# A change to a kernel

A Trainium2 kernel in Tile. Each change is traced through the code before it is run; then its result is given, and at the end why.

## The inputs

From the reference program:

~~~python
D_MODEL = 1024
BATCH = 1
SEQ = 256
DEPTH = 2
GRID_W = 64
CTX_LEN = 256
CHUNK = 128
EPS = 1e-6
ROPE_THETA = 10000.0
N_MOD = 9
A_WIDTH = D_MODEL // 2
A_GROUPS = 8
A_GROUP_DIM = A_WIDTH // A_GROUPS
ATT_HEADS = 8
ATT_KV_HEADS = 2
ATT_GROUP = ATT_HEADS // ATT_KV_HEADS
ATT_HEAD_DIM = (D_MODEL // 2) // ATT_HEADS
ATT_Q = ATT_HEADS * ATT_HEAD_DIM
ATT_KV = ATT_KV_HEADS * ATT_HEAD_DIM
EVEN_IN = 2 * A_WIDTH + ATT_Q + 2 * ATT_KV
EVEN_CAT = A_WIDTH + ATT_Q
ML_HEADS = 8
ML_QK_DIM = (D_MODEL // 2) // ML_HEADS
ML_V_DIM = D_MODEL // ML_HEADS
ML_QK = ML_HEADS * ML_QK_DIM
ML_V = ML_HEADS * ML_V_DIM
CONV_WIDTH = 3
ODD_IN = 2 * ML_QK + 2 * ML_V + 4 * ML_HEADS
FFN_HIDDEN = ((8 * D_MODEL // 3 + 127) // 128) * 128
N_EVEN = (DEPTH + 1) // 2
N_ODD = DEPTH // 2
kernel_name = "hybrid_gmlp_gqa_mlstm_dit_trunk"
_drawn_inputs = setup_inputs
def setup_inputs(seed: int = 0) -> dict:
    key = jax.random.key(seed)
    ks = jax.random.split(key, 24)
    def nrm(k, shape, scale=1.0):
        return jax.random.normal(k, shape, jnp.float32) * scale
    d, f = D_MODEL, FFN_HIDDEN
    gi = nrm(ks[18], (N_ODD, 2, ML_HEADS), 0.1)
    gf = jnp.linspace(3.0, 6.0, ML_HEADS, dtype=jnp.float32) + nrm(ks[19], (N_ODD, 2, ML_HEADS), 0.1)
    ml_gate_b = jnp.stack([gi[:, 0], gf[:, 0], gi[:, 1], gf[:, 1]], axis=1).reshape(N_ODD, 4 * ML_HEADS)
    return {
        "x": nrm(ks[0], (BATCH, SEQ, d)),
        "c": nrm(ks[1], (BATCH, d)),
        "ctx": nrm(ks[2], (BATCH, CTX_LEN, d)),
        "c_ctx": nrm(ks[3], (d,)),
        "mod_w": nrm(ks[4], (DEPTH, d, N_MOD * d), 0.5 * d ** -0.5),
        "mod_b": nrm(ks[5], (DEPTH, N_MOD * d), 0.1),
        "norm_g": 1.0 + nrm(ks[6], (DEPTH, 3, d), 0.1),
        "ffn_w13": nrm(ks[7], (DEPTH, 2, d, 2 * f), d ** -0.5),
        "ffn_w2": nrm(ks[8], (DEPTH, 2, f, d), f ** -0.5),
        "ab_w_in": nrm(ks[9], (N_EVEN, d, EVEN_IN), d ** -0.5),
        "ab_gate_norm_g": 1.0 + nrm(ks[10], (N_EVEN, A_WIDTH), 0.1),
        "ab_spatial_w": nrm(ks[11], (N_EVEN, A_GROUPS, CHUNK, CHUNK), CHUNK ** -0.5),
        "ab_spatial_b": 1.0 + nrm(ks[12], (N_EVEN, A_GROUPS, CHUNK), 0.1),
        "ab_q_norm_g": 1.0 + nrm(ks[13], (N_EVEN, ATT_HEAD_DIM), 0.1),
        "ab_k_norm_g": 1.0 + nrm(ks[14], (N_EVEN, ATT_HEAD_DIM), 0.1),
        "ab_w_out": nrm(ks[15], (N_EVEN, EVEN_CAT, d), EVEN_CAT ** -0.5),
        "ml_w_in": nrm(ks[16], (N_ODD, d, ODD_IN), d ** -0.5),
        "ml_conv_w": nrm(ks[17], (N_ODD, CONV_WIDTH, 2 * ML_QK), CONV_WIDTH ** -0.5),
        "ml_gate_b": ml_gate_b,
        "ml_out_norm_g": 1.0 + nrm(ks[20], (N_ODD, ML_V), 0.1),
        "ml_w_out": nrm(ks[21], (N_ODD, ML_V, d), ML_V ** -0.5),
        "final_norm_g": 1.0 + nrm(ks[22], (d,), 0.1),
    }
def setup_inputs(seed=0):
    import zlib
    import numpy as np
    out = dict(_drawn_inputs(seed))
    spreads = {}
    factors = {'ab_gate_norm_g': 3.298,
     'ab_spatial_b': 3.44,
     'ab_q_norm_g': 8.0,
     'ab_k_norm_g': 8.0,
     'ml_out_norm_g': 3.347}
    for name, (base, spread) in spreads.items():
        noise = np.random.default_rng([zlib.crc32(name.encode()), seed]).standard_normal(out[name].shape)
        drawn = base * np.exp(spread * noise) if base else spread * noise
        out[name] = jnp.asarray(drawn.astype(out[name].dtype))
    for name, factor in factors.items():
        out[name] = (out[name] * factor).astype(out[name].dtype)
    return out
~~~

## The kernel

This version passes the check below. Parts that the changes do not touch are left out, as marked.

~~~python
from contextlib import ExitStack, nullcontext
import concourse.bass as bass
import concourse.tile as tile
from concourse import mybir
from concourse.masks import make_identity
from concourse._compat import with_exitstack
F32 = mybir.dt.float32
F32R = mybir.dt.float32r
AF = mybir.ActivationFunctionType
ALU = mybir.AluOpType
AX = mybir.AxisListType
PSUM = bass.MemoryType.PSUM
P = 128
D = 1024
KD = D // P
T = 512
HT = 256
FH = 2816
KF = FH // P
EPS = 1e-6
# ... lines 21 to 26 stand in the diff
ONDVE = (((0, 6), (0, 7), (0, 8)), ((1, 0), (1, 1), (1, 2)), ((1, 6), (1, 7), (1, 8)))
STEPS = (
    ("D", "D", "D", "DV", "DVV", "VV", "VV", "V", "VVV", "VV", "VV", "VV", "V"),
    ("V", "V", "V", "VV", "V", "VD", "V", "VD", "VD"),
)
LATROUND = (1, 10)
MIXDIRECT = {1: (10, 11), 4: (12, 13), 7: (14, 15)}
ODDDIRECT = (10, 14, 18)
SOFF = 2
# ... lines 36 to 73 left out
):
# ... lines 75 to 79 left out
    const = ctx.enter_context(tc.tile_pool(name="const", bufs=1))
    zp = ctx.enter_context(tc.tile_pool(name="zp", bufs=1))
    rawp = ctx.enter_context(tc.tile_pool(name="rawp", bufs=4))
# ... lines 83 to 90 left out
    def wraw(src, k0, nk, c0, ncol, p=None):
        raw = (p or rawp).tile([P, 2048], F32, tag="raw", name="raw", bufs=7 if p else 4)
        v = raw[:, : nk * ncol].rearrange("p (k c) -> p k c", c=ncol)
        nc.sync.dma_start(
            out=v,
# ... lines 96 to 105 stand in the diff
    def mm3(ps, ah, al, bh, bl, start, stop):
        pe.matmul(ps, ah, bh, start=start, stop=False)
        pe.matmul(ps, ah, bl, start=False, stop=False)
        pe.matmul(ps, al, bh, start=False, stop=stop)
    def tr(out_ps, in_sb, n=P):
        pe.transpose(out_ps, in_sb, ident[:n, :n])
    def rstd_of(dst, src, scale):
        n = dst.shape[-1]
        dve.tensor_scalar(dst, src, scale, EPS, op0=ALU.mult, op1=ALU.add)
        pool.tensor_tensor(dst, dst, mhalf[: dst.shape[0], :n], op=ALU.pow)
    ident = const.tile([P, P], F32, name="ident")
    make_identity(nc, ident)
# ... lines 118 to 125 left out
    xin = xstack.enter_context(tc.tile_pool(name="xin", bufs=4))
# ... lines 127 to 132 left out
    def load_mod(k):
        raw = xin.tile([P, KD, 2, P], F32, tag="raw", name="mod0", bufs=7)
        for v in range(2):
            nc.sync.dma_start(
                out=raw[:, :, v],
                in_=mod_w[0][:, v * D + k * P : v * D + (k + 1) * P].rearrange("(k p) c -> p k c", p=P),
            )
        return raw
# ... lines 141 to 151 left out
    for l in range(2):
        br = xin.tile([72, P], F32, tag="brows", name="brows", bufs=2)
        nc.sync.dma_start(out=br, in_=mod_b[l].rearrange("(r p) -> r p", p=P))
        brs.append(br)
# ... lines 156 to 159 left out
    def token_tile(t):
        xt = xts[t]
        sq = xin.tile([P, D], F32, tag="raw", name="sq", bufs=7)
# ... lines 163 to 173 left out
        ps = abank("c_ps")
# ... lines 175 to 180 left out
    convw = cols[:, 56:80].rearrange("p (j r) -> p j r", j=3)
# ... lines 182 to 184 left out
        ps = abank("cols_ps")
# ... lines 186 to 191 left out
    def mod_round(k, raw):
        ps = abank("mod_ps")
        for i in range(4):
            for j in range(4):
                kh, v = j // 2, j % 2
                pe.matmul(
                    ps[32 * j : 32 * (j + 1), :P],
                    s_flat[:, 4 * (kh * 4 + i) + SOFF : 4 * (kh * 4 + i) + SOFF + 32],
                    raw[:, kh * 4 + i, v, :],
# ... lines 201 to 205 left out
    def mod_out(k, ps):
# ... lines 207 to 212 left out
        bb = modb[:, 0, k : 2 * KD : KD].unsqueeze(2).to_broadcast([P, 2, 2])
        dve.tensor_tensor(part, pv[:, 0], bb, op=ALU.add)
        dve.tensor_tensor(modT[0][:, k : 2 * KD : KD, :], pv[:, 1], part, op=ALU.add)
    group = {}
    hidp = [None]
    mraw, macc = [None], [None]
    def mod_load(l, r, kh):
        if mraw[0] is None:
            with tc.high_priority(offset=RAWLEAD):
                return wraw(mod_w[l], 4 * kh, 4, r * 512, 512)
        raw = mraw[0]().rearrange("p (k c) -> p k c", c=512)
        nc.sync.dma_start(
            out=raw,
            in_=mod_w[l][512 * kh : 512 * (kh + 1), r * 512 : (r + 1) * 512].rearrange("(k p) c -> p k c", p=P),
        )
        return raw
    def mod_round_dve(l, r):
        nv = 1 if (l, r) >= LATROUND else 2
        r0, n = next((a, b - a) for a, b in GROUPS[l] if a <= r < b)
        m = r - r0
        acc = macc[0](m, nv)
        for kh in range(2):
            raw = mod_load(l, r, kh)
            for k in range(4):
                for v in range(nv):
                    s1 = s_st[:, 4 * kh + k, SOFF + v : SOFF + v + 1]
                    if kh == 0 and k == 0:
                        dve.tensor_scalar(acc[v], raw[:, k], s1, None, op0=ALU.mult)
                    else:
                        dve.scalar_tensor_tensor(acc[v], raw[:, k], s1, acc[v], op0=ALU.mult, op1=ALU.add)
# ... lines 243 to 246 left out
        ps = group["ps"]
        with tc.high_priority(offset=GROUPED) if mraw[0] is None else nullcontext():
# ... lines 249 to 277 left out
    def mod_direct(l, rounds, halves=1):
        n = len(rounds)
        ps = abank("mdir_ps")
        for m, r in enumerate(rounds):
            for kh in range(2):
                raw = mod_load(l, r, kh)
                for j in range(4):
                    c0 = 4 * (4 * kh + j) + SOFF - 2 * m
# ... lines 286 to 322 left out
    def stats_from(acc, half):
        part, last = acc["sum"], acc["last"][half]
        st = abank("st_ps")
        for t in range(2):
            c0 = half * HT + t * P
# ... lines 328 to 341 left out
    def spread(rs):
        bc = abank("bc_ps")
        for t in range(2):
            dg = tmp.tile([P, P], F32, tag="diag", name="diag")
            dve.tensor_scalar(dg, ident, rs[:, t : t + 1], None, op0=ALU.mult)
            pe.matmul(bc[:, t * P : (t + 1) * P], ones, dg, start=True, stop=True)
        return bc
    def norm_z(l, i, half, bc, A, ks, z):
        B = mvec(l, 3 * i)
        sl = slice(half * HT, (half + 1) * HT)
        for k in ks:
# ... lines 353 to 357 left out
            if half == 1 and zctx[0] is not None:
                act.activation(zctx[0][:, k], t, AF.Identity, bias=B[:, k, half : half + 1])
            dve.scalar_tensor_tensor(
# ... lines 361 to 364 left out
                op0=ALU.add,
# ... lines 366 to 368 left out
    def norm_A(A, l, i, ks):
        n = ks.stop - ks.start
        nv = 1 if (l, 2 * (3 * i + 1)) >= LATROUND else 2
        dve.scalar_tensor_tensor(
            A[:, ks, :nv],
            mvec(l, 3 * i + 1)[:, ks, :nv],
            1.0,
            ng[:, l, i, ks].unsqueeze(2).to_broadcast([P, n, nv]),
            op0=ALU.add,
            op1=ALU.mult,
        )
    def new_A(l, i):
        A = tmp.tile([P, KD, 2], F32, tag="normA", name="normA")
        norm_A(A, l, i, slice(0, KD))
        return A
    def resid(acc, d, ps, c0, n, gate):
        for half in range(2):
            a, b = max(c0, half * HT), min(c0 + n, (half + 1) * HT)
            if a >= b:
                continue
            dve.scalar_tensor_tensor(
                hT[:, d, a:b],
                ps[:, a - c0 : b - c0],
# ... lines 392 to 394 left out
                op1=ALU.add,
            )
        if acc is None:
            return
        part = acc["sum"]
        if d == 0:
            act.activation(part[:, c0 : c0 + n], hT[:, d, c0 : c0 + n], AF.Square)
        elif d < KD - 1:
            sq = tmp.tile([P, T], F32, tag="sil", name="sq", bufs=NSIL)
            act.activation(sq[:, :n], hT[:, d, c0 : c0 + n], AF.Square)
            dve.tensor_tensor(part[:, c0 : c0 + n], part[:, c0 : c0 + n], sq[:, :n], op=ALU.add)
        else:
            sq = tmp.tile([P, HT], F32, tag="sil", name="sqlast", bufs=NSIL)
            act.activation(sq[:, :n], hT[:, d, c0 : c0 + n], AF.Square)
            acc["last"][c0 // HT] = sq
    def new_acc():
        return {"sum": tmp.tile([P, T], F32, tag="acc", name="acc", bufs=1), "last": {}}
    class Next:
# ... lines 413 to 415 left out
        def prep(self):
            if self.z is None:
                self.z = new_z(T if self.halves == 2 else T + 2)
                self.A = new_A(self.l, self.i)
        def feature(self, d):
            if self.halves == 2:
                return
            if self.z is None:
                self.prep()
                B = mvec(self.l, 3 * self.i)[:, :, 0:1].to_broadcast([P, KD, 2])
# ... lines 426 to 433 left out
        def half(self, acc, half):
# ... lines 435 to 440 left out
            def scale():
# ... lines 442 to 446 left out
            pend.extend([stats, scale])
    class Final:
# ... lines 449 to 451 left out
        def feature(self, d):
            if self.hg is None:
# ... lines 454 to 462 left out
        def finish(self, acc):
            rs = rstd(stats_from(acc, 0))
            self.turn(1)
            for hf in range(2):
                for t in range(2):
                    o = self.ot[:, hf * 2 + t, :512]
                    if t == 0:
                        act.activation(o, self.ps[hf, t], AF.Copy, scale=rs[:, t : t + 1])
                    else:
                        dve.tensor_scalar(o, self.ps[hf, t], rs[:, t : t + 1], None, op0=ALU.mult)
                    nc.sync.dma_start(out=out[0, t * P : (t + 1) * P, hf * 512 : (hf + 1) * 512], in_=o)
    def ffn(l, i, z, N, parts, nxt, first=None, raw=None, final=None):
        acc = new_acc()
        work = (s for r in (16, 17) for s in mod_round_dve(l, r))
# ... lines 477 to 483 stand in the diff
                sil = tmp.tile([P, T], F32, tag="sil", name="sil", bufs=NSIL)
                act.activation(sil[:, :N], pg[:, :N], AF.Silu)
                dve.tensor_tensor(sil[:, :N], sil[:, :N], pu[:, :N], op=ALU.mult)
                act.copy(hh[:, f], sil[:, :N])
                dve.tensor_tensor(hl[:, f], sil[:, :N], hh[:, f].bitcast(F32), op=ALU.subtract)
            def hidden_raw(f, pg, pu):
                col = hp.tile([P, 2], F32, tag="col", name="col", bufs=2)
                gu = hp.tile([P, 2, HT], F32, tag="gu", name="gu", bufs=2)
                for n, ps in enumerate((pg, pu)):
                    dve.tensor_copy(col[:, n : n + 1], ps[:, HT : HT + 1])
                    dve.tensor_tensor(gu[:, n], ps[:, :HT], raw.bc, op=ALU.mult)
                sil = tmp.tile([P, T], F32, tag="sil", name="sil", bufs=NSIL)
                act.activation(sil[:, :HT], gu[:, 0], AF.Silu, bias=col[:, 0:1])
                dve.scalar_tensor_tensor(sil[:, :HT], gu[:, 1], col[:, 1:2], sil[:, :HT], op0=ALU.add, op1=ALU.mult)
                act.copy(hh[:, f], sil[:, :HT])
                dve.tensor_tensor(hl[:, f], sil[:, :HT], hh[:, f].bitcast(F32), op=ALU.subtract)
            for cc in range(KF // 2):
                if cc == 0 and first is not None:
# ... lines 502 to 504 left out
                if cc == 1 and first is not None:
# ... lines 506 to 510 left out
                if cc == 0:
                    ws = [wsplit(r[:, :, j * P : (j + 1) * P], KD, P) for j in range(2) for r in (rg, ru)]
                    pss = [bank() for _ in range(4)]
                    if raw is not None:
# ... lines 515 to 517 left out
                        for n, (a, k) in enumerate(order):
                            if n in RAWPOKES:
                                poke()
                            mm3(
                                pss[a][:, : HT + 2], ws[a][0][:, k], ws[a][1][:, k],
# ... lines 523 to 527 left out
                    for n, (c0, c1) in enumerate(parts):
# ... lines 529 to 533 left out
                        for a, k in order:
                            if a == 0 and k in POKES:
                                poke()
                            mm3(
                                pss[a][:, c0:c1], ws[a][0][:, k], ws[a][1][:, k],
                                z[0][:, k, c0:c1], z[1][:, k, c0:c1], k == 0, k == KD - 1,
# ... lines 540 to 542 left out
                else:
                    for j in range(2):
                        if cc == 1 and j == 0 and first is not None:
                            continue
                        pss = []
                        for r in (rg, ru):
                            wh, wl = wsplit(r[:, :, j * P : (j + 1) * P], KD, P)
                            ps = abank("ps") if raw is not None and cc == 1 else bank()
                            for k in range(KD):
                                mm3(ps[:, :N], wh[:, k], wl[:, k], z[0][:, k, :N], z[1][:, k, :N], k == 0, k == KD - 1)
                            pss.append(ps)
# ... lines 554 to 558 left out
            for dp in range(KD // 2):
                last = dp == KD // 2 - 1
                for half, (c0, c1) in enumerate([(0, HT), (HT, T)] if last and N == T else [(0, N)]):
                    pss = [bank() for _ in range(2)]
                    for k0, nk in ((0, 8), (8, 7), (15, 7)):
                        if final is not None and last and k0 == 15:
                            final.turn(0)
                        r = wraw(w2[l, i], k0, nk, dp * 256, 256)
                        for j in range(2):
                            wh, wl = wsplit(r[:, :, j * P : (j + 1) * P], nk, P)
                            for k in range(nk):
# ... lines 570 to 572 left out
                                mm3(
                                    pss[j][:, c0:c1], wh[:, k], wl[:, k],
                                    hh[:, kk, c0:c1], hl[:, kk, c0:c1], kk == 0, kk == KF - 1,
                                )
                    for j in range(2):
                        resid(acc, dp * 2 + j, pss[j][:, c0:c1], c0, c1 - c0, gate)
                        if final is not None:
                            final.feature(dp * 2 + j)
                    if last and nxt is not None:
                        nxt.half(acc, half)
            if final is not None:
                final.finish(acc)
    def ffn512(l, i, z, nxt, direct, ondve, first=None):
        acc = new_acc()
        W = w13[l, i]
# ... lines 588 to 596 left out
        with tc.tile_pool(name=f"hid{l}{i}", bufs=1) as hp:
            hidp[0] = hp
            mraw[0] = lambda: hp.tile([P, 2048], F32, tag="q", name="mraw", bufs=2)
            def acc_tiles(m, nv):
                if m % 2:
                    return [tmp.tile([P, T], F32, tag="sil", name="mod_acc", bufs=NSIL) for _ in range(nv)]
                return [hp.tile([P, T], F32, tag="sl", name="mod_acc", bufs=2) for _ in range(nv)]
            macc[0] = acc_tiles
            nh = max(b - a for a, b in CHUNKS)
            hh = hp.tile([P, nh, T], F32R, name="hh")
            hl = hp.tile([P, nh, T], F32R, name="hl")
            lat, ctx = slice(0, HT), slice(HT, T)
            lo4, hi4 = slice(0, 4), slice(4, 8)
            B = {"B11": (lo4, lat), "B21": (hi4, lat), "B22": (hi4, ctx), "T1": (lo4, ctx)}
            mov = {n: (z[0][:, ks, ts], z[1][:, ks, ts]) for n, (ks, ts) in B.items()}
            for n in ("T2", "T3", "T4"):
                mov[n] = tuple(hp.tile([P, 4, HT], F32R, name=f"{n}{p}") for p in "hl")
# ... lines 614 to 621 left out
                zf[name] = rawp.tile([P, KD, HT], F32, tag="raw", name=name, bufs=4)
# ... lines 623 to 641 left out
            def src(cc, u, kh):
                c0 = (1 - u) * FH + cc * 256
# ... lines 644 to 646 left out
            class Pair:
# ... lines 648 to 650 left out
                    r = rawp.tile([P, 2048], F32, tag="raw", name="rsum", bufs=4)
# ... lines 652 to 654 left out
                    r = rawp.tile([P, 2048], F32, tag="raw", name="rpl", bufs=4)
# ... lines 656 to 659 left out
                def split(self, n):
                    raw = self.raw
# ... lines 662 to 689 left out
            def sil_tile(name):
                return hp.tile([P, T], F32, tag="sl", name=name, bufs=2)
# ... lines 692 to 778 left out
            else:
                rg, ru = load_cc(0)
                ws = [wsplit(r[:, :, j * P : (j + 1) * P], KD, P) for j in range(2) for r in (rg, ru)]
# ... lines 782 to 786 left out
                for n, ts in enumerate((lat, ctx)):
# ... lines 788 to 795 left out
                    for a, k in order:
                        if a == 0 and k in POKES:
                            poke()
                        mm3(pss[a][:, ts], ws[a][0][:, k], ws[a][1][:, k], z[0][:, k, ts], z[1][:, k, ts], k == 0, k == KD - 1)
# ... lines 800 to 806 left out
            for ch, (f0, f1) in enumerate(CHUNKS):
                open_pair(pr)
                while cc * 2 < f1:
                    nx = Pair(cc + 1) if (cc + 1) * 2 < f1 else None
                    pair_products(pr, nx, cc * 2 - f0, ahead.pop())
                    ahead.append(False)
# ... lines 813 to 818 left out
                for dp in range(KD // 2):
                    if dp == 3 and ch == 0:
                        pr = Pair(cc)
                    last = ch == len(CHUNKS) - 1 and dp == KD // 2 - 1
                    def load_block(k0, n):
                        if not spare:
                            t = rawp.tile([P, 2048], F32, tag="raw", name="raw2", bufs=4)
                            spare.extend([half_tile(t, 1), half_tile(t, 0)])
                        v = spare.pop()[:, :n]
                        nc.sync.dma_start(
                            out=v,
                            in_=w2[l, i][(f0 + k0) * P : (f0 + k0 + n) * P, dp * 256 : (dp + 1) * 256].rearrange(
# ... lines 831 to 833 left out
                        return wsplit(v, n, 256)
                    pss = [bank() for _ in range(2)]
                    kept = {}
                    for half, ts in enumerate((lat, ctx) if last else (slice(0, T),)):
                        for k0, n in blocks:
# ... lines 839 to 841 left out
                            for j in range(2):
                                cs = slice(j * P, (j + 1) * P)
# ... lines 844 to 856 left out
                        def finish(dp=dp, pss=pss, ts=ts, ch=ch):
                            for j in range(2):
                                resid(acc if ch else None, dp * 2 + j, pss[j][:, ts], ts.start, ts.stop - ts.start, gate)
                        if ch == 0 and dp == 0:
                            late.append(finish)
# ... lines 862 to 870 left out
    def fm_weights(src, c0):
        r = wraw(src, 0, KD, c0, 256)
        return [wsplit(r[:, :, j * P : (j + 1) * P], KD, P) for j in range(2)]
    def fm_body(ws, z, N, consume, between=None):
        for j in range(2):
            wh, wl = ws[j]
            ps = bank()
            for k in range(KD):
                mm3(ps[:, :N], wh[:, k], wl[:, k], z[0][:, k, :N], z[1][:, k, :N], k == 0, k == KD - 1)
                if k == 3 and N == T:
                    yield
                if k == 3 and between is not None:
                    between()
            consume(j, ps[:, :N])
            yield
    def tm_weights(src, c0):
        r = wraw(src, 0, KD, c0, 256)
        return [wsplit(r[:, 4 * s : 4 * s + 4, :], 4, 256) for s in range(2)]
    def tm_tile(ws, t, z, consume, between=None):
        ps = bank()
        o = ps[:, :256]
        sl = slice(t * P, (t + 1) * P)
        for k in range(KD):
            wh, wl = ws[k // 4]
            if between is not None and k == 4:
# ... lines 896 to 901 left out
    def tm_body(ws, z, consume):
        for t in range(4):
            tm_tile(ws, t, z, consume)
            yield
    def stream(chunks):
        ws = chunks[0][0]()
        for n, (_, body) in enumerate(chunks):
            here = ws
            if n + 1 < len(chunks):
                ws = chunks[n + 1][0]()
            yield from body(here)
    def out_proj(load, korder, zh, zl, N, gate, nxt):
        acc = new_acc()
        for q in range(2):
# ... lines 916 to 922 stand in the diff
                def step(a, k):
                    if a not in pss:
                        pss[a] = (bank if a < 2 or N < T or ko == 0 else abank)()[:, : c1 - c0]
                    mm3(
                        pss[a], ws[a][0][:, k], ws[a][1][:, k],
                        zh[:, k, c0:c1], zl[:, k, c0:c1], k == korder[0], k == korder[-1],
                    )
                early = [(a, k) for k in korder[:ko] for a in range(4)]
                if N == T:
# ... lines 932 to 936 left out
                for a in range(4):
# ... lines 938 to 941 left out
                    resid(acc, q * 4 + a, pss[a], c0, c1 - c0, gate)
# ... lines 943 to 947 left out
    def even_mixer(l, z, em, nxt):
        W = ab_w_in[0]
# ... lines 950 to 966 left out
        lo64, hi64 = slice(0, 64), slice(64, 128)
# ... lines 968 to 972 left out
        def ssq_rstd(ps, nh, dst, scale):
# ... lines 974 to 976 left out
            dve.tensor_reduce(dst, sq[:, :n].rearrange("p (h d) -> p h d", d=HD), axis=AX.X, op=ALU.add)
            k = 1.0 / (scale * scale)
            dve.tensor_scalar(dst, dst, k / HD, k * EPS, op0=ALU.mult, op1=ALU.add)
            pool.tensor_tensor(dst, dst, mhalf[:, :nh], op=ALU.pow)
        def rope_g(t, ps, nh, which, dst):
            n = nh * HD
            p3 = ps.rearrange("p (h d) -> p h d", d=HD)
            if t >= 2:
                dve.tensor_tensor(dst, p3, gb[:, which].unsqueeze(1).to_broadcast([P, nh, HD]), op=ALU.mult)
# ... lines 986 to 990 left out
            dve.tensor_tensor(dst, p3, tabC[:, t, which].unsqueeze(1).to_broadcast([P, nh, HD]), op=ALU.mult)
            for h in range(2):
                dve.tensor_tensor(
                    sv[:, :, h].rearrange("p (n x) e -> p n x e", x=2),
                    qv[:, :, 1 - h].rearrange("p (n x) e -> p n x e", x=2),
                    tv[:, :, h].unsqueeze(1).to_broadcast([P, nh, 2, 16]),
                    op=ALU.mult,
                )
            pool.tensor_tensor(dst, dst, s3[:, :n].rearrange("p (h d) -> p h d", d=HD), op=ALU.add)
# ... lines 1000 to 1004 left out
        def q_transpose(t):
# ... lines 1006 to 1009 left out
            p3 = pt.rearrange("p (j t) -> p j t", j=4)
            for w in range(2):
                own, other = (lo64, hi64) if w == 0 else (hi64, lo64)
                act.copy(qst[t][own, :, w], p3[own])
                dve.tensor_tensor(qst[t][other, :, w], p3[own], qst[t][own, :, w].bitcast(F32), op=ALU.subtract)
        def k_transpose(t):
# ... lines 1016 to 1018 left out
            sl = slice(t * P, (t + 1) * P)
            p3 = pt[:, : 2 * P].rearrange("p (w t) -> p w t", w=2)
            act.copy(kst[:, :, 0, sl], p3)
            dve.tensor_tensor(kst[:, :, 1, sl], p3, kst[:, :, 0, sl].bitcast(F32), op=ALU.subtract)
        def use_kv(t, ps):
# ... lines 1024 to 1030 left out
            dve.tensor_tensor(
                ks.rearrange("p (h w d) -> p h w d", h=2, w=2),
                k3.unsqueeze(2).to_broadcast([P, 2, 2, HD]),
                rs[:, :2].unsqueeze(2).unsqueeze(3).to_broadcast([P, 2, 2, HD]),
# ... lines 1035 to 1038 left out
        wq = [tm_weights(W, 1024 + 256 * w) for w in range(2)]
# ... lines 1040 to 1043 left out
        for w in range(2):
# ... lines 1045 to 1048 left out
            if w == 0:
                wkv = tm_weights(W, 1536)
        wv0 = tm_weights(W, 512)
# ... lines 1052 to 1098 left out
        def gate_pair(i):
# ... lines 1100 to 1111 left out
            dve.scalar_tensor_tensor(
# ... lines 1113 to 1115 left out
                bbc[:, i].unsqueeze(1).to_broadcast([P, 4, P]),
                op0=ALU.mult,
                op1=ALU.add,
# ... lines 1119 to 1122 left out
        def v_part(cv):
            return (lambda: tm_weights(W, 512 + cv * 256)) if cv else (lambda: wv0), lambda ws: tm_body(ws, z, use_v(cv))
        def u_part(cv):
# ... lines 1126 to 1129 left out
            return (lambda: fm_weights(W, cv * 256)), lambda ws: fm_body(ws, z, T, use_u)
        def gmlp():
            return stream([v_part(0), u_part(0), v_part(1), u_part(1)])
# ... lines 1133 to 1136 left out
        def att_score(n):
# ... lines 1138 to 1141 left out
            for w in range(2):
# ... lines 1143 to 1151 left out
                scs.append(sc)
# ... lines 1153 to 1155 left out
            for w in range(2):
# ... lines 1157 to 1160 left out
                act.activation(
                    pr[:, :nk], scs[w][:, :nk], AF.Exp, bias=mx[:, w : w + 1], scale=rq, accum_out=sm[:, w : w + 1]
                )
                prs.append(pr)
# ... lines 1165 to 1179 left out
        def att_value(n):
# ... lines 1181 to 1194 left out
            if p == 3:
                pv3 = pv.rearrange("p (i t) -> p i t", i=4)
                sl = slice(t * P, (t + 1) * P)
# ... lines 1198 to 1207 left out
        def wout(dp):
            raw = rawp.tile([P, 2048], F32, tag="raw", name="raw")
            v = raw.rearrange("p (k c) -> p k c", c=256)
            cs = slice(dp * 256, (dp + 1) * 256)
# ... lines 1212 to 1220 left out
        for n in range(16):
            if n in MIXDIRECT:
                rounds = mod_direct(0, MIXDIRECT[n])
            if rounds is not None:
# ... lines 1225 to 1227 left out
            if next(g, "end") == "end":
                if og_ is None:
# ... lines 1230 to 1237 left out
    def odd_mixer(l, z, om, nxt):
        W = ml_w_in[0]
        hidp[0] = om
        mraw[0] = None
        macc[0] = lambda m, nv: [om.tile([P, 512], F32, tag="mod_acc", name="mod_acc", bufs=1)]
        work = (s for r in range(12, 16) for s in mod_round_dve(l, r))
        direct = mod_direct(l, (10, 11))
# ... lines 1245 to 1259 stand in the diff
        for cq in range(2):
            for _ in fm_body(wq[cq], z, HT, lambda j, ps: conv_silu(cq * 2 + j, ps, HT, qT[:, cq * 2 + j]), poke):
                pass
        settle()
        G0 = 3072
        gw = rawp.tile([P, 2048], F32, tag="raw", name="gw")
# ... lines 1266 to 1269 left out
        for gi, r0 in ((0, 0), (2, 32), (1, 64), (3, 96)):
            nc.sync.dma_start(
                out=gwv[:, :, r0 : r0 + 8],
                in_=W[:, G0 + 8 * gi : G0 + 8 * gi + 8].rearrange("(k p) c -> p k c", p=P),
            )
            nc.sync.dma_start(
                out=gbias[r0 : r0 + 8, :], in_=gate_b[0, 8 * gi : 8 * gi + 8].rearrange("(g o) -> g o", o=1)
            )
        wh, wl = wsplit(gwv, KD, P)
        gps = bank("gate_ps")
        for k in range(KD):
# ... lines 1281 to 1298 stand in the diff
        act.activation(ab[fr], ab[fr], AF.Exp, scale=-1.0)
        uu = om.tile([P, T], F32, tag="gt", name="uu", bufs=7)
        dve.tensor_scalar(uu[fr], ab[fr], 1.0, None, op0=ALU.add)
        ln = om.tile([P, T], F32, tag="gt", name="ln", bufs=7)
        act.activation(ln[fr], uu[fr], AF.Ln)
# ... lines 1304 to 1321 left out
        for n in range(4):
            s = slice(n * P, (n + 1) * P)
            dve.tensor_tensor_scan(out=bcum[:, s], data0=LF[:, s], data1=LF[:, s], initial=0.0, op0=ALU.add, op1=ALU.bypass)
# ... lines 1325 to 1329 left out
        for n in range(4):
            s = slice(n * P, (n + 1) * P)
# ... lines 1332 to 1334 left out
            if n < 3:
                e = (n + 1) * P - 1
                dve.tensor_tensor(mst[:, n + 1 : n + 2], bcum[:, e : e + 1], M[:, e : e + 1], op=ALU.add)
# ... lines 1338 to 1342 left out
        for n in range(4):
            e = (n + 1) * P - 1
            s = slice(n * P, (n + 1) * P)
            act.activation(ep[:, s], cc[:, s], AF.Exp, bias=NM[:, e : e + 1])
            if n in (1, 2):
                act.activation(aN[:, n - 1 : n], mst[:, n : n + 1], AF.Exp, bias=NM[:, e : e + 1])
            if n >= 2:
                act.activation(aj[:, (n - 2) * P : (n - 1) * P], NM[:, s], AF.Exp, bias=mst[:, n : n + 1])
# ... lines 1351 to 1356 stand in the diff
        reorder(pk, cc, 0, 0)
        reorder(pk, cc, 32, 32)
        pkl = om.tile([64, 3, HT], F32, name="pkl")
        for i, (src, off) in enumerate(((fl, 0), (NM, HT), (aj, 0))):
# ... lines 1361 to 1365 left out
        def sel(d, p):
            return selp[:, d, 2 * p : 2 * p + 2, :].rearrange("r h c -> r (h c)")
# ... lines 1368 to 1373 left out
        def columns():
# ... lines 1375 to 1384 left out
                    i = P + 8 + 2 * (d * 4 + p)
                    pe.matmul(pt[:, i : i + 2], sel(d, p)[0:64].bitcast(F32), aN, start=True, stop=True)
            act.copy(tokf, pt[:, :P].rearrange("p (t r) -> p t r", t=2))
            dve.tensor_copy(ogT, pt[:, P : P + 8])
# ... lines 1389 to 1395 stand in the diff
        def v_part(p):
            def body(ws):
                vs[p] = om.tile([P, 4, 2, VW], F32, tag="v", name="v", bufs=2)
                pool.memset(vs[p][:, :, :, ML_V:VW], 1.0)
                return tm_body(
                    ws, z, lambda t, ps: act.copy(vs[p][:, t, :, 0:ML_V], ps.rearrange("p (h e) -> p h e", e=ML_V))
                )
            return (lambda: tm_weights(W, 1024 + p * 256)), body
        def o_part(p):
            def body(ws):
                sgs[p] = om.tile([P, 2, HT], F32, tag="sg", name="sg", bufs=4)
                def use_o(j, ps):
                    act.activation(sgs[p][:, j], ps, AF.Sigmoid)
                    dve.tensor_scalar(sgs[p][:, j], sgs[p][:, j], ogT[:, 2 * p + j : 2 * p + j + 1], None, op0=ALU.mult)
# ... lines 1410 to 1416 stand in the diff
            pt = abank("kt_ps")
            for t in range(4):
                tr(pt[:, t * P : (t + 1) * P], kT[:, p, t * P : (t + 1) * P])
            ek = om.tile([P, 6, P], F32, tag="ek", name="ek", bufs=2)
            for n in range(3):
                for d in range(2):
                    t = seq[d][n]
                    c0 = 64 + 32 * d + 2 * p
                    dve.tensor_tensor(
                        ek[:, 2 * n + d].rearrange("p (h e) -> p h e", e=64),
                        pt[:, t * P : (t + 1) * P].rearrange("p (h e) -> p h e", e=64),
                        tokc[:, t, c0 : c0 + 2].unsqueeze(2).to_broadcast([P, 2, 64]),
# ... lines 1429 to 1431 left out
            for n in range(3):
# ... lines 1433 to 1445 left out
                else:
                    for d in range(2):
                        dve.scalar_tensor_tensor(
                            C[:, d, n - 1], C[:, d, 2 - n], adec[:, d * 4 + p, n - 1 : n], ps3[:, d], op0=ALU.mult, op1=ALU.add
# ... lines 1450 to 1455 left out
            dve.scalar_tensor_tensor(
                qas[p],
                qT[:, p].unsqueeze(1).to_broadcast([P, 2, HT]),
# ... lines 1459 to 1466 left out
        def weights(h):
            p, w = h // 2, h % 2
            hp = slice(64 * w, 64 * w + 64)
            nmb = abank("nmb_ps")
            for d in range(2):
                pe.matmul(
                    nmb[:, d * HT : (d + 1) * HT],
                    selh[:, 32 * d + h : 32 * d + h + 1].to_broadcast([P, P]),
# ... lines 1475 to 1479 left out
            for t in range(2):
                ts = slice(t * P, (t + 1) * P)
                pe.matmul(st[:, ts], kT[hp, p, ts], qT[hp, p, ts], start=True, stop=True)
            wt = om.tile([P, 512], F32, tag="gt", name="wt", bufs=7)
            for d in range(2):
                for t in range(2):
                    o = d * HT + t * P
                    dve.tensor_scalar(
                        wt[:, o : o + P], nmb[:, o : o + P], tokc[:, t, 32 * d + h : 32 * d + h + 1], 0.0, op0=ALU.add, op1=ALU.min
# ... lines 1489 to 1491 left out
            pool.tensor_tensor(w4, w4, mask.unsqueeze(2).to_broadcast([P, 2, 2, P]), op=ALU.mult)
            w3 = wt.rearrange("p (d j) -> p d j", d=2)
            dve.tensor_tensor(w3, w3, st[:, :HT].unsqueeze(1).to_broadcast([P, 2, HT]), op=ALU.mult)
            wts[h] = wt
        def combine(h):
            p, w = h // 2, h % 2
            hp = slice(64 * w, 64 * w + 64)
            hs = om.tile([P, 2, ML_V], F32, tag="hs", name="hs", bufs=3)
            ss = om.tile([P, 2], F32, tag="ss", name="ss", bufs=3)
            for t in range(2):
                nd = abank("nd_ps")
                nd3 = nd[:, : 2 * VW].rearrange("p (d e) -> p d e", e=VW)
                for d in range(2):
# ... lines 1505 to 1508 left out
                    pe.matmul(
                        nd3[:, d, :], qas[p][hp, d, t * P : (t + 1) * P], Cs[p][hp, d, idx, :], start=False, stop=True
# ... lines 1511 to 1516 left out
                act.activation(hs[:, t], nd3[:, 0, 0:ML_V], AF.Copy, scale=dn[:, 0:1])
                dve.scalar_tensor_tensor(hs[:, t], nd3[:, 1, 0:ML_V], dn[:, 1:2], hs[:, t], op0=ALU.mult, op1=ALU.add)
# ... lines 1519 to 1534 left out
        def run(n):
            for _ in range(n):
                next(g, None)
                ran[0] += 1
                if ran[0] in FILLODD:
                    with tc.high_priority(offset=LEAD):
                        next(work, None)
                if ran[0] in ODDDIRECT:
# ... lines 1543 to 1550 stand in the diff
        og_ = out_proj(lambda dp: wraw(ml_w_out[0], 0, KD, dp * 256, 256), list(range(KD)), rh, rl, HT, mvec(l, 5), nxt)
        for h in range(8):
            if h < 7 and h % 2 == 0:
                weights(h + 1)
            run(1)
            if h < 6:
                run(1)
# ... lines 1558 to 1586 left out
    wraws = [rawp.tile([P, 2048], F32, tag="raw", name="raw0", bufs=4).rearrange("p (k c) -> p k c", c=256) for _ in wcol]
    first = [bank() for _ in range(4)] + [abank() for _ in range(2)]
    wsp = []
    for a in range(6):
        wp, nb = (whp, NWH) if a < 4 else (xin, 2)
        wsp.append(
# ... lines 1593 to 1604 left out
    def mod_part(k):
        if k not in mods:
            mods[k] = load_mod(k)
        if k % 2 == 0:
            ks = slice(k, k + 2)
            for i in range(4):
                load_w(i, ks, slice(0, P if i >= 2 else 256))
        mod_out(k, sums[k] if k in sums else mod_round(k, mods[k]))
        norm_A(A, 0, 0, slice(k, k + 1))
# ... lines 1614 to 1628 left out
    for i in (2, 3):
        load_w(i, slice(0, KD), slice(P, 256))
# ... lines 1631 to 1637 left out
    with tc.tile_pool(name="em", bufs=1) as em:
# ... lines 1639 to 1647 left out
    with tc.tile_pool(name="om", bufs=1) as om:
        odd_mixer(1, z, om, nxt)
    ffn(1, 1, nxt.z, HT, [(0, HT)], None, raw=nxt, final=Final())
# ... lines 1651 to 1668 left out
def kernel(**inputs):
# ... lines 1670 to 1678 left out
    for name, a in vals.items():
        arrays[f"in_{name}_dram"] = a
        args.append(nc.dram_tensor(f"in_{name}_dram", a.shape, _mybir.dt.from_np(a.dtype), kind="ExternalInput").ap())
    for i, (shape, dtype) in enumerate(_OUTS):
        dt = _mybir.dt.from_np(_np.dtype(dtype))
        args.append(nc.dram_tensor(f"out_{i}_dram", shape, dt, kind="ExternalOutput").ap())
# ... lines 1685 to 1688 left out
~~~

## The check

Each version is built for the chip and then run in the instruction-level simulator with its race detector on. The run must end, and the outputs must be finite and agree with the reference within bounds. A version can fail by a data race, a semaphore race, a deadlock, NaN or inf, wrong values, a read of memory that it has not written, or a refusal by the build. The simulator fills memory that was never written with NaN and refuses most reads of bytes that still belong to an earlier tile. Tile gives a tile its slot at its first write; tiles of one tag take their slots in the order in which the code first writes them, while other ready work may be reordered; a deadlock over slots is found when the kernel is built. The race detector takes semaphore waits and drains, with what follows from them, as order. Queue order serves between TensorE's matmuls and transposes, except in the row-tile case below; on another engine it does not order a compute instruction's write after an earlier compute instruction's read, whatever the distance. It also counts as data races, when nothing orders them, two engines on one PSUM bank and 32-partition quadrant, reads included; two matmuls from different row tiles of one tiling mode into one bank and quadrant; and two Pool instructions in which different Q7 cores both read or both write the same 16 partitions, the cores being counted from each operand's start partition. A wait on an engine's compute instruction covers its earlier compute instructions. Most reads of SBUF or PSUM bytes last written under another tensor's name are refused, padding included.

## Change 1, to the kernel above

~~~diff
--- before.py
+++ after.py
@@ -21,6 +21,7 @@
 HD = 64
 LEAD = 60
 RAWLEAD = 160
+CONVLEAD = 300
 GROUPED = 400
 GROUPS = (((6, 9),), ((0, 3), (6, 9), (12, 16), (16, 18)))
 DIRECT = (((0, (4, 5)), (0, (9,))), ((0, (16, 17)), (1, (3,))), ((1, (4, 5)), (1, (9,))))
@@ -96,10 +97,14 @@
             in_=src[k0 * P : (k0 + nk) * P, c0 : c0 + ncol].rearrange("(k p) c -> p k c", p=P),
         )
         return v
-    def wsplit(view, a, b):
+    def wsplit(view, a, b, into=None):
+        if into is not None:
+            return split_into(view, *into)
         hi_t, lo_t = (whp.tile([P, 1024], F32R, tag=tg, name=tg) for tg in ("whi", "wlo"))
         hi = hi_t[:, : a * b].rearrange("p (a b) -> p a b", b=b)
         lo = lo_t[:, : a * b].rearrange("p (a b) -> p a b", b=b)
+        return split_into(view, hi, lo)
+    def split_into(view, hi, lo):
         act.copy(hi, view)
         dve.tensor_tensor(lo, view, hi.bitcast(F32), op=ALU.subtract)
         return hi, lo
@@ -477,7 +482,7 @@
         with tc.tile_pool(name=f"hid{l}{i}", bufs=1) as hp:
             hidp[0] = hp
             mraw[0] = lambda: hp.tile([P, 2048], F32, tag="mraw", name="mraw", bufs=1)
-            macc[0] = lambda m, nv: [hp.tile([P, T], F32, tag="mod_acc", name="mod_acc", bufs=2)]
+            macc[0] = lambda m, nv: [hp.tile([P, T], F32, tag="gu", name="mod_acc", bufs=2)]
             hh = hp.tile([P, KF, N], F32R, name="hh")
             hl = hp.tile([P, KF, N], F32R, name="hl")
             def hidden(f, pg, pu):
@@ -916,7 +921,12 @@
             ws = []
             for dp in range(2):
                 r = load(2 * q + dp)
-                ws += [wsplit(r[:, :, j * P : (j + 1) * P], KD, P) for j in range(2)]
+                for j in range(2):
+                    into = None
+                    if N < T and q == 1 and dp == 0 and j == 0:
+                        t = rawp.tile([P, 2, KD, P], F32R, tag="raw", name="wq1", bufs=4)
+                        into = (t[:, 0], t[:, 1])
+                    ws.append(wsplit(r[:, :, j * P : (j + 1) * P], KD, P, into))
             for half, (c0, c1) in enumerate([(0, HT), (HT, T)] if N == T else [(0, N)]):
                 pss = {}
                 ko = 6 if q == 0 and half == 0 else 0
@@ -1245,15 +1255,17 @@
         VW = ML_V + 2
         def conv_silu(j, ps, N, dst):
             y = om.tile([P, T], F32, tag="gt", name="cy", bufs=7)
-            act.activation(y[:, :N], ps, AF.Copy, scale=convw[:, 1, j : j + 1])
+            with tc.high_priority(offset=CONVLEAD):
+                act.activation(y[:, :N], ps, AF.Copy, scale=convw[:, 1, j : j + 1])
             y3 = y[:, :N].rearrange("p (s t) -> p s t", t=HT)
             p3 = ps.rearrange("p (s t) -> p s t", t=HT)
-            dve.scalar_tensor_tensor(
-                y3[:, :, 1:HT], p3[:, :, 0 : HT - 1], convw[:, 0, j : j + 1], y3[:, :, 1:HT], op0=ALU.mult, op1=ALU.add
-            )
-            dve.scalar_tensor_tensor(
-                y3[:, :, 0 : HT - 1], p3[:, :, 1:HT], convw[:, 2, j : j + 1], y3[:, :, 0 : HT - 1], op0=ALU.mult, op1=ALU.add
-            )
+            with tc.high_priority(offset=CONVLEAD):
+                dve.scalar_tensor_tensor(
+                    y3[:, :, 1:HT], p3[:, :, 0 : HT - 1], convw[:, 0, j : j + 1], y3[:, :, 1:HT], op0=ALU.mult, op1=ALU.add
+                )
+                dve.scalar_tensor_tensor(
+                    y3[:, :, 0 : HT - 1], p3[:, :, 1:HT], convw[:, 2, j : j + 1], y3[:, :, 0 : HT - 1], op0=ALU.mult, op1=ALU.add
+                )
             act.activation(dst, y[:, :N], AF.Silu)
         qT = om.tile([P, 4, HT], F32, name="qT")
         wq = [fm_weights(W, cq * 256) for cq in range(2)]
@@ -1281,18 +1293,7 @@
             mm3(gps, wh[:, k], wl[:, k], z[0][:, k], z[1][:, k], k == 0, k == KD - 1)
         G = om.tile([P, T], F32, tag="gt", name="G", bufs=7)
         act.activation(G, gps, AF.Identity, bias=gbias)
-        selp = om.tile([P, 2, 8, 64], F32R, name="selp")
-        selh = om.tile([P, 64], F32R, name="selh")
-        for q in range(2):
-            qr = slice(64 * q, 64 * q + 64)
-            dve.tensor_copy(selh[qr], ident[qr, qr])
-            for d in range(2):
-                c0 = 64 * q + 32 * d
-                dve.tensor_copy(selp[qr, d], ident[qr, c0 : c0 + 8].unsqueeze(2).to_broadcast([64, 8, 64]))
-        mask = om.tile([P, 2, P], F32, name="mask")
-        pool.memset(mask, 0.125)
-        pool.affine_select(mask[:, 0], mask[:, 0], pattern=[[1, P]], compare_op=ALU.is_ge, fill=0.0, base=0, channel_multiplier=-1)
-        pool.affine_select(mask[:, 1], mask[:, 1], pattern=[[-1, P]], compare_op=ALU.is_ge, fill=0.0, base=0, channel_multiplier=1)
+        wk0 = fm_weights(W, 512)
         fr = slice(64, 128)
         ab = om.tile([P, T], F32, tag="gt", name="ab", bufs=7)
         dve.scalar_tensor_tensor(ab[fr], G[fr], -1.0, G[fr], op0=ALU.mult, op1=ALU.max)
@@ -1351,6 +1352,18 @@
         fl = om.tile([64, HT], F32, name="fl")
         dve.tensor_tensor(fl, NM[:, HT:T], bcum[:, HT:T], op=ALU.subtract)
         act.activation(fl, fl, AF.Exp)
+        selp = om.tile([P, 2, 8, 64], F32R, name="selp")
+        selh = om.tile([P, 64], F32R, name="selh")
+        for q in range(2):
+            qr = slice(64 * q, 64 * q + 64)
+            dve.tensor_copy(selh[qr], ident[qr, qr])
+            for d in range(2):
+                c0 = 64 * q + 32 * d
+                dve.tensor_copy(selp[qr, d], ident[qr, c0 : c0 + 8].unsqueeze(2).to_broadcast([64, 8, 64]))
+        mask = om.tile([P, 2, P], F32, name="mask")
+        pool.memset(mask, 0.125)
+        pool.affine_select(mask[:, 0], mask[:, 0], pattern=[[1, P]], compare_op=ALU.is_ge, fill=0.0, base=0, channel_multiplier=-1)
+        pool.affine_select(mask[:, 1], mask[:, 1], pattern=[[-1, P]], compare_op=ALU.is_ge, fill=0.0, base=0, channel_multiplier=1)
         pk = om.tile([P, T], F32, tag="gt", name="pk", bufs=7)
         reorder(pk, ep, 64, 0)
         reorder(pk, ep, 96, 32)
@@ -1389,7 +1402,7 @@
             dve.tensor_copy(adec, pt[:, P + 8 : P + 24].rearrange("p (i n) -> p i n", n=2))
         kT = om.tile([P, 4, T], F32, name="kT")
         def k_part(ck):
-            return (lambda: fm_weights(W, 512 + ck * 256)), lambda ws: fm_body(
+            return (lambda: fm_weights(W, 512 + ck * 256) if ck else wk0), lambda ws: fm_body(
                 ws, z, T, lambda j, ps: conv_silu(4 + ck * 2 + j, ps, T, kT[:, ck * 2 + j])
             )
         vs, sgs = {}, {}
@@ -1410,7 +1423,7 @@
                 return fm_body(ws, z, HT, use_o)
             return (lambda: fm_weights(W, 2048 + p * 256)), body
         def kvo():
-            return stream([k_part(0), k_part(1), v_part(0)] + [o_part(p) for p in range(4)] + [v_part(p) for p in range(1, 4)])
+            return stream([k_part(0), k_part(1), v_part(0), v_part(1)] + [o_part(p) for p in range(4)] + [v_part(p) for p in (2, 3)])
         seq = ((2, 3, 0), (3, 2, 1))
         Cs, qas = {}, {}
         def states(p):
@@ -1543,8 +1556,8 @@
                     next(direct, None)
         run(8)
         run(4)
+        run(4)
         columns()
-        run(4)
         states(0)
         weights(0)
         run(4)
~~~

### Trace

**Step 1. The hunks, in order.**
- `CONVLEAD = 300`: a constant.
- `wsplit(..., into=None)` and `split_into`: the same two instructions with an optional destination.
- `ffn`: `macc[0]` moves from tag "mod_acc" to tag "gu" of `hp`, bufs 2, 2 KiB each.
- `out_proj`: one weight pair of q=1 goes into a `rawp` tile `wq1`, tag "raw", 4 slots.
- `conv_silu`: priority around its first ACT copy and two DVE operations, tag "gt".
- `selp`, `selh` and `mask` move below `fl`; `wk0 = fm_weights(W, 512)` takes their old place.
- `k_part(0)` returns `wk0`.
- `kvo`: `v_part(1)` moves ahead of the o parts.
- `run(4)` moves ahead of `columns()`.

**Step 2. The split destination.** `t = rawp.tile([P, 2, KD, P], F32R, tag="raw", ...)` holds 2·8·128·4 = 8192 bytes per partition, the same as a `[P, 2048]` F32 tile, so the tag does not grow. `t[:, 0]` is [128, 8, 128], and `r[:, :, j * P : (j + 1) * P]` has the same shape. ACT writes `hi`, and DVE writes `lo` from `hi.bitcast(F32)`; both are SBUF operands starting at partition 0. `mm3` takes `ws[a][0][:, k]`, a contiguous [128, 128] slice. Both halves are fully written under the name `wq1` before `step` reads them, so every byte is covered.

**Step 3. Can `wq1` starve tag "raw"?** In `out_proj` with N = HT, q = 1, the first writes run: r(dp=0) by DMA, `wq1` by `act.copy`, r(dp=1) by DMA. `wq1` lives until the matmuls of a = 0 end; the two r tiles end at their splits. At most three of four slots are needed. Those matmuls need `ws[0]`, `rh`/`rl` and a PSUM tile. `ko` is 0 for q = 1, so `early` is empty, and the group for a = 0 uses `bank`. None of these needs a raw tile first written later. The next FFN's loads on this tag follow with three slots left, and each ends at its own consumer. Use of `whp` drops by one pair. No cycle forms.

**Step 4. `mod_acc` sharing "gu".** Can two `mod_acc` tiles, or one with a rotating `gu`, block each other? Rounds 16 and 17 compare as (1, 16) ≥ `LATROUND`, so nv = 1 and the one-element list is enough. `[P, T]` and `[P, 2, HT]` are both 2048 bytes, and each is written whole: `acc[v]` by the first `tensor_scalar` over 512 columns, `gu` by n = 0 and 1.

How long an acc lives depends partly on lines 243 to 246, left out. The printed `odd_mixer` gives `bufs=1` for rounds 12 to 15 of one group, so an acc must be released without waiting for its group's later rounds; otherwise round 13 could not start. Rounds 16 and 17 therefore need not be held together.

If acc 16 held one slot, `gu` for f = 0, 1, 2 could pass one at a time through the other. Each `gu` ends at its Silu and the following `scalar_tensor_tensor`, which need `sil` and `col`, not a further `gu`.

**Step 5. A cycle through PSUM?** At cc = 1 the raw path takes `abank("ps")`, freed by `hidden_raw`, which needs a `gu` slot. Were that slot only obtainable from acc 16, and acc 16's end in turn waiting for an abank, a cycle could arise. Slots come from a free pool, so f = 2 can take the slot f = 1 gives back, and acc 16 need not end first. Acc 17 enters in code order after acc 16 has its last accessors traced. The remaining risk is the unseen abank count; no printed line makes a cycle.

**Step 6. `conv_silu`.** The three operations keep their data edges: ACT writes `y`, then DVE rewrites `1:HT`, then `0:HT-1`. Tile derives these from accesses, so priority changes choice only among ready work. First writes of "gt" remain in code order. The `ps` reads by ACT and DVE on one bank are ordered through `y` for the first pair, and the two DVE operations share an engine. The final Silu stays outside but reads `y` after both.

**Step 7. Moved constants.** Printed readers: `selp` in `sel`, called from `columns`; `selh` and `mask` in `weights`. All stand after the new place. Lines 1304 to 1342 are partly left out; what prints between the old and new place (`ab`, `uu`, `ln`, scans, `ep`, `fl`) names none of the three. The Pool operations on `mask` start at partition 0, so each Q7 core keeps its own partitions. The DVE copies keep their 64-row operands.

**Step 8. `wk0`.** It follows `wsplit(gwv, ...)` and `gps`, and takes two `whi`/`wlo` pairs, held until `k_part(0)`. The next printed use of `whp` is `k_part(1)` inside `stream`, which ran beside `k_part(0)` before as well: four pairs together, like the four of `out_proj`. The lambda's condition picks `wk0` for `ck` = 0 and columns 768 for 1. 512 + 0·256 = 512 matches.

**Step 9. The order of `kvo`.** Yields: k parts 4 each (two j, with an extra yield at k = 3 for N = T), v parts 4, o parts 2. New totals: k0 1–4, k1 5–8, v0 9–12, v1 13–16, o0 to o3 17–24, v2 25–28, v3 29–32.

Does anything before `columns()` need `ogT`? `use_o` reads it. The third run ends at yield 16, v1's last; `body` of o0 is entered only at call 17, after `columns()`. At v1 `stream` loads only o0's weights. That order is exact, with no step to spare.

**Step 10. Consumers in the head loop.** Twenty steps come before it; h = 0 makes 21 and 22, h = 1 makes 23 and 24, h = 5 ends at 32. o0 is ready at 18, before `combine(0)`; o3 at 24, well before h = 6. v1 is now earlier. v2 begins at 25, as before (4+4+4+8+4 = 24), so tag "v" with two slots sees v0, v1, then v2 after heads 0 and 1, unchanged. All four `sg` tiles have their own slots.

**Step 11. `columns()` later.** `tokc`, `adec` and `ogT` are read by `states(0)`, `weights(0)` and o0, all after it. `pk` stays live a little longer in "gt", but v1 takes no "gt" tile. `ran` = 14 now triggers `direct` before `columns()`; `direct` was open from 10 at the latest if 10 starts it, so its bank already spanned `columns()`.

**Step 12. Weighing.** No fault that is certain on every schedule was found. The riskiest new access is `mod_acc` in tag "gu"; it is closed by equal sizes, full writes, and the `bufs=1` line of `odd_mixer`. Next comes `ogT` before o0, closed by the yield count. What remains is a slot deadlock through unseen pool sizes. The forecast is a pass.

Verdict before the run: it passes the check (chance of passing: 88 in 100).

### Result

The version passed the check. It also gave the right result on a Trainium2 chip.

## Why change 1 passed

A near version read memory that it had not written, or went out of bounds:

~~~text
RuntimeError: Attempt to read data for sbuf tensor ogT_13777 (id: 1419) accessed memory that's potentially conflicting with
  - hl_9877 (line 612, id: 1032)
~~~

From that version to this one:

~~~diff
--- before.py
+++ after.py
@@ -1424,5 +1424,5 @@
             return (lambda: fm_weights(W, 2048 + p * 256)), body
         def kvo():
-            return stream([k_part(0), k_part(1), v_part(0)] + [o_part(p) for p in range(4)] + [v_part(p) for p in range(1, 4)])
+            return stream([k_part(0), k_part(1), v_part(0), v_part(1)] + [o_part(p) for p in range(4)] + [v_part(p) for p in (2, 3)])
         seq = ((2, 3, 0), (3, 2, 1))
         Cs, qas = {}, {}
~~~

The most fragile place is the call `columns()`, now placed after the third run: `run(8)`, `run(4)`, `run(4)` advance the stream 16 times before it. `columns()` holds `dve.tensor_copy(ogT, pt[:, P : P + 8])`, the printed write of `ogT`, and `use_o` reads `ogT[:, 2 * p + j : 2 * p + j + 1]`.

In the passing order, `k_part(0)`, `k_part(1)`, `v_part(0)` and `v_part(1)` yield 4 each, so call 16 is the last of `v_part(1)`. Call 17 is the first to enter an o body, after `columns()`. The `kvo` line with `v_part(1)` moved forward keeps this right.

The near version differs only in that line. There three parts fill 12 calls, and calls 13 to 16 run `o_part(0)` and `o_part(1)` in full. Their reads of `ogT` are traced before its write, so its bytes still belong to an earlier tile. The message says so: `ogT_13777` conflicts with `hl_9877`. The old kernel was safe with the old list because `columns()` came after 12 calls. The rule, that most reads of bytes that still belong to an earlier tile are refused, is the checker's, and the message shows it applied; the yield counts come from the code.

The trace in hindsight. The forecast was right. Step 9 decided it: "That order is exact, with no step to spare". Recounted, 4+4+4+4 = 16 calls precede `columns()`, and the near version's failure is the one that step asks about. One premise of steps 4 and 5 does not fit the printed code: at cc = 1 the products write only `ps[:, :N]` with N = HT, while `hidden_raw` reads `ps[:, HT : HT + 1]`, which the printed lines write only at cc = 0. So as printed `gu` serves f = 0 and 1, not f = 2, and the `abank("ps")` tiles of cc = 1 are not shown to wait for a `gu` slot; this weakens the cycle that step 5 feared and leaves its conclusion standing. Step 10's totals also hold: 20 calls before the head loop, 32 by h = 5, v2 at call 25 both before and after. Steps 4 and 5 rested on left-out lines for how long a `mod_acc` tile and the abank slots live; step 7 on left-out lines between the two places; step 10 on where `combine` is called. The pass settles the doubt about a slot deadlock for this build, and the run on the chip gave the right result.

To carry over. When a generator is advanced by a fixed count and a call that writes a tile moves past some of those advances, count the yields of each part and check that no part reading the tile is entered before the write is traced.
